# A change to a kernel

A Trainium2 kernel in raw Bass. Each change is traced through the code before it is run; then its result is given, and at the end why.

## The inputs

From the reference program:

~~~python
D_MODEL = 1024
BATCH = 1
SEQ = 256
DEPTH = 2
GRID_W = 64
CTX_LEN = 256
EPS = 1e-6
N_MOD = 6
HEAD_DIM = 64
N_Q_HEADS = 8
N_KV_HEADS = 2
Q_PER_KV = N_Q_HEADS // N_KV_HEADS
WINDOW = 128
ATTN_BLOCK = 128
BAND = 3 * ATTN_BLOCK
ROPE_BASE = 10000.0
FNET_GROUPS = 4
FNET_GROUP_DIM = 128
FNET_WIDTH = FNET_GROUPS * FNET_GROUP_DIM
HYENA_WIDTH = 512
HYENA_ORDER = 2
SHORT_CONV = 3
FILTER_EMB = 33
FILTER_BANDS = (FILTER_EMB - 1) // 2
FILTER_HIDDEN = 64
DECAY_TARGET = 1e-2
FAST_DECAY_PCT = 0.3
SLOW_DECAY_PCT = 1.5
ATTN_WIDTH = N_Q_HEADS * HEAD_DIM
KV_WIDTH = N_KV_HEADS * HEAD_DIM
N_BRANCHES = 3
Q_OFF = 0
K_OFF = Q_OFF + ATTN_WIDTH
V_OFF = K_OFF + KV_WIDTH
F_OFF = V_OFF + KV_WIDTH
H_OFF = F_OFF + FNET_WIDTH
G_OFF = H_OFF + (HYENA_ORDER + 1) * HYENA_WIDTH
IN_WIDTH = G_OFF + N_BRANCHES * D_MODEL
N_EXPERTS = 16
N_GROUPS = 4
EXPERTS_PER_GROUP = N_EXPERTS // N_GROUPS
TOP_K = 2
EXPERT_FF = 1024
EXPERT_BLOCK = 128
~~~

The reference program's inputs, by name, type and shape:

~~~text
x: float32 [1, 256, 1024]
c: float32 [1, 1024]
ctx: float32 [1, 256, 1024]
c_ctx: float32 [1024]
w_mod: float32 [2, 1024, 6144]
b_mod: float32 [2, 6144]
norm_mix: float32 [2, 1024]
norm_ffn: float32 [2, 1024]
w_in: float32 [2, 1024, 5888]
attn_sink: float32 [2, 8]
conv_w: float32 [2, 3, 1536]
conv_b: float32 [2, 1536]
filt_w1: float32 [2, 33, 64]
filt_b1: float32 [2, 64]
filt_freq: float32 [2, 64]
filt_w2: float32 [2, 64, 64]
filt_b2: float32 [2, 64]
filt_w3: float32 [2, 64, 2048]
hyena_bias: float32 [2, 2, 512]
w_branch_attn: float32 [2, 512, 1024]
w_branch_fnet: float32 [2, 512, 1024]
w_branch_hyena: float32 [2, 512, 1024]
w_out: float32 [2, 1024, 1024]
w_router: float32 [1024, 16]
b_router: float32 [16]
w_exp_gate: float32 [2, 16, 1024, 1024]
w_exp_up: float32 [2, 16, 1024, 1024]
w_exp_down: float32 [2, 16, 1024, 1024]
norm_final: float32 [1024]
~~~

## The kernel

This version passes the check below. Parts that the changes do not touch are left out, as marked.

~~~python
from contextlib import ExitStack
import concourse.bass as bass
from concourse import mybir
F32 = mybir.dt.float32
F32R = mybir.dt.float32r
I32 = mybir.dt.int32
ALU = mybir.AluOpType
ACT = mybir.ActivationFunctionType
AX = mybir.AxisListType
P = 128
D = 1024
KB = D // P
SEQ = 256
DEPTH = 2
HD = 64
NH = 8
NKV = 2
NE = 16
EPS = 1e-6
HY = 512
CH = 512
SLOT = KB * CH
HALF = SLOT // 2
N_RAW, N_SPLIT = 6, 3
PER_EXPERT = 12
PER_LAYER = PER_EXPERT * NE
W_OFF = {"q": 0, "kv": 512, "f": 768, "v": 1280, "x1": 1792, "x2": 2304, "ga": 2816, "gf": 3840, "gh": 4864}
ROWS_PER_PART = 64
OVER_BLOCKS = [3, 1]
MAGIC = 12582912.0
TWO_PI = (6.28125, 0.0019350051879882812, 3.019915981956753e-07)
INV_2PI = 0.15915494309189535
PI = 3.1415925
C_ID, C_TRI, C_ONE = 0, 128, 256
C_DFT = 384
C_INV = C_DFT + 2 * 6 * P
C_ROPE = C_INV + 4 * SEQ
C_MASK = C_ROPE + 2 * 4 * HD
C_EXP = C_MASK + 2 * 512
C_END = C_EXP + 64
FR0, FR1, FI0, FI1, FIZ, FRN = range(6)
def tokens_of(l):
    return [0, 1, 2, 3] if l < DEPTH - 1 else [0, 1]
def plan_jobs(l):
    T = tokens_of(l)
    S = list(range(len(T) // 2))
    out = []
    def job(who, *name):
        out.append((name, who))
    for tb in range(4):
        for half in range(2):
# ... lines 52 to 97 left out
        for half in range(2):
# ... lines 99 to 103 left out
        for half in range(2):
# ... lines 105 to 109 left out
def filter_jobs(l, g):
    taps = [[("f3", l, o, d, tt) for d in range(2) for tt in range(2)] for o in range(2)]
    spec = [[("fk", l, o, b) for b in range(5)] for o in range(2)]
    return [[("fl", l, 1)], [("fl", l, 2)], taps[0], [("fn", l, 0)], spec[0] + taps[1], [("fn", l, 1)], spec[1]][g]
OPENING = []
# ... lines 115 to 119 left out
def hybrid_kernel(nc, A, out):
# ... lines 121 to 127 left out
    DONE = {n: i + 1 for i, n in enumerate(order)}
# ... lines 129 to 132 left out
    def w_in(l, name, n, cols):
        o = W_OFF[name] + n * CH
        return A["w_in"][l, :, o:o + cols].rearrange("(k p) n -> p k n", p=P)
# ... lines 136 to 164 left out
    with ctx:
        def sb(name, shape, dt=F32):
            return ctx.enter_context(nc.sbuf_tensor(name, shape, dt))
        def sem(name):
            return ctx.enter_context(nc.semaphore(name))
        bank = [ctx.enter_context(nc.psum_tensor(f"bank{i}", [P, 512], F32)) for i in range(8)]
        ring_at = -(-nc.sbuf_base // 32) * 32
        ring = sb("ring", [P, 6 * SLOT])
# ... lines 173 to 180 left out
        ident = const[:, C_ID:C_ID + P]
# ... lines 182 to 188 left out
        M = 3 * SLOT
        def lent(a, n):
            return ring[:, M + a:M + a + n]
# ... lines 192 to 221 left out
        PT = work[:, 2048:3072].rearrange("p (i k n) -> p i k n", i=2, k=4)
# ... lines 223 to 240 left out
        xs = mixed[:, 0:2048].rearrange("p (i n) -> p i n", i=2)
        silu = mixed[:, 4096:5120].rearrange("p (i n) -> p i n", i=2)
        hexp = mixed[:, 5120:6144].rearrange("p (i n) -> p i n", i=2)
        hT_flat = hT[:, :, :].rearrange("p k n -> p (k n)")
        ys = work[:, 2048:4096].rearrange("p (i n) -> p i n", i=2)
        over_xT = work[:, 0:1024].rearrange("p (k n) -> p k n", k=KB)
        over_hT = hT_flat[:, 0:1024].rearrange("p (k n) -> p k n", k=KB)
        def parts(name, shape, at):
            return nc.alloc_sbuf_tensor_at(name, shape, F32R, offset=at)
        w_hi = parts("w_hi", [P, N_SPLIT, 4, CH], ring_at + 4 * M)
        w_lo = parts("w_lo", [P, N_SPLIT, 4, CH], ring_at + 4 * (M + N_SPLIT * HALF))
        hexpT_hi = parts("hexpT_hi", [P, 2, KB, P], hT_at)
        hexpT_lo = parts("hexpT_lo", [P, 2, KB, P], hT_at + 4 * 2048)
        xsT_hi = parts("xsT_hi", [P, 2, KB, P], mixed_at + 4 * 2048)
        xsT_lo = parts("xsT_lo", [P, 2, KB, P], work_at)
# ... lines 256 to 277 left out
        spec_dram = nc.dram_tensor("spec_dram", (DEPTH, P, 2 * 5 * HY), F32, kind="Internal").ap()
        mod_dram = nc.dram_tensor("mod_dram", (DEPTH, 2, 6, D), F32, kind="Internal").ap()
        hp_dram = nc.dram_tensor("hp_dram", (DEPTH * 2, SEQ + 2, 3 * HY), F32, kind="Internal").ap()
        ys_dram = nc.dram_tensor("ys_dram", (P * NE, D), F32, kind="Internal").ap()
        ys_over = [nc.dram_tensor(f"ys_over{l}", (P * NE * OVER_BLOCKS[l], D), F32, kind="Internal").ap()
                   for l in range(DEPTH)]
        h2_of = [nc.dram_tensor(f"h2_dram{l}", (P * len(tokens_of(l)), D), F32, kind="Internal").ap() for l in range(DEPTH)]
        row_tok_of = [nc.dram_tensor(f"row_tok{l}", (P * ROWS_PER_PART, 1), I32, kind="Internal").ap()
                      for l in range(DEPTH)]
        slot_loaded = [sem(f"slot_loaded{i}") for i in range(6)]
# ... lines 288 to 331 left out
        xt_mm = sem("xt_mm")
        xt_hi = sem("xt_hi")
        xt_lo = sem("xt_lo")
        hi_done = sem("hi_done")
        lo_done = sem("lo_done")
        w_used = sem("w_used")
        silu_done = sem("silu_done")
        h_done = sem("h_done")
        ht_mm = sem("ht_mm")
        ht_hi = sem("ht_hi")
        ht_lo = sem("ht_lo")
        ys_took = sem("ys_took")
# ... lines 344 to 354 left out
        T_BEFORE = [0, 4]
        ROWS_AT = {(0, 0): 0, (0, 1): 4, (1, 0): 8, (1, 1): 12}
        N_SMALL = 16 * 11
        def expert_w(l, name, e, n, rows=slice(0, D)):
            w = A[name]
            if isinstance(e, int):
                return w[l, e, rows, n * CH:(n + 1) * CH].rearrange("(k p) n -> p k n", p=P)
            return w[l, bass.ds(e, 1), rows, n * CH:(n + 1) * CH].rearrange("o (k p) n -> p (o k) n", p=P)
        def slot(s, cols=CH):
            return ring[:, s * SLOT:s * SLOT + KB * cols].rearrange("p (k n) -> p k n", k=KB)
        def raw(i):
            return ring[:, i * HALF:(i + 1) * HALF].rearrange("p (k n) -> p k n", k=4)
        EXPERT_CHUNKS = (("w_exp_gate", 0), ("w_exp_up", 0), ("w_exp_gate", 1), ("w_exp_up", 1),
                         ("w_exp_down", 0), ("w_exp_down", 1))
        def ready_at(e, p):
            if isinstance(e, int):
                p = p - 8 if e == NE else p
                return (PER_EXPERT * e - 4 if e else 0) + p + 1
            return e * PER_EXPERT + (p - 3)
        def position(e, p):
            if isinstance(e, int) and e == 0:
                return p
            return (p + 2 - (8 if isinstance(e, int) and e == NE else 0)) % N_RAW
        def turns(e):
            return 8 if isinstance(e, int) and e == 0 else PER_EXPERT
        @block.sync
        def _(sp):
            sp.dma_start(const[:, :], A["k_const"]).then_inc(const_loaded, 16)
            owner = [None] * 3
            def wait_slot(s):
                if owner[s] is not None:
                    sp.wait_ge(owner[s][0], owner[s][1])
            def conv_loads(l, c):
                T = tokens_of(l)
                i = 3 * T_BEFORE[l] + c * len(T)
                for b in range(2):
                    sp.wait_ge(hp_stored[b], 16 * (i + len(T)) // 2)
                if c > 0:
                    sp.wait_ge(conv_done, i)
                sp.dma_start(conv_w[:, 0:3, :], A["conv_w"][l, :, c * HY:(c + 1) * HY].partition_broadcast(P))\
                    .then_inc(convw_loaded, 16)
                sp.dma_start(conv_w[:, 3, :], A["conv_b"][l, c * HY:(c + 1) * HY].partition_broadcast(P))\
                    .then_inc(convw_loaded, 16)
                for tb in T:
                    if i >= 2:
                        sp.wait_ge(conv_done, i - 1)
                    for j in range(3):
                        r = (tb % 2) * P + j
                        sp.dma_start(stage[:, i % 2, j, :], hp_dram[2 * l + tb // 2, r:r + P, c * HY:(c + 1) * HY])\
                            .then_inc(stage_loaded[i % 2], 16)
                    i += 1
            n = 0
            for l in range(DEPTH):
                until = layer_start[l + 1] if l + 1 < DEPTH else len(mix)
                while n < until:
# ... lines 410 to 414 left out
                    else:
                        dst = slot(s, src.shape[-1])
                    sp.dma_start(dst, src).then_inc(slot_loaded[2 * s], 16)
                    owner[s] = (mm_done, DONE[last])
                    n += 1
                    if key[0] == "in" and key[2] in ("kv", "q", "f"):
                        conv_loads(key[1], ("kv", "q", "f").index(key[2]))
                def load(e, p):
                    name, half = EXPERT_CHUNKS[p // 2]
                    i = position(e, p) % N_RAW
                    if isinstance(e, int) and e == 0 and p < N_RAW:
                        wait_slot(i // 2)
                    else:
                        sp.wait_ge(lo_done, ready_at(e, p) + (l * PER_LAYER - N_RAW))
                    rows = slice(p % 2 * 512, p % 2 * 512 + 512)
                    sp.dma_start(raw(i), expert_w(l, name, e if p < 8 else e - 1, half, rows)).then_inc(slot_loaded[i], 16)
                def turn(e):
                    for p in range(turns(e)):
                        load(e, p)
# ... lines 434 to 441 left out
                o = over[l]
                sp.wait_ge(idx_ready, 2 * l + 2)
                busiest = sp.value_load(most[0:1, 0:1], min_val=0, max_val=512)
                with sp.If(busiest > P):
                    sp.wait_ge(w_used, (l + 1) * PER_LAYER)
                    def load_all(e, done):
                        if done is not None:
                            sp.wait_ge(o["d"], done)
                        for c, (name, half) in enumerate(EXPERT_CHUNKS):
                            sp.dma_start(slot(c), expert_w(l, name, e, half)).then_inc(o["w"], 16)
                    load_all(0, None)
                    with sp.Fori(1, NE) as e:
                        load_all(e, e)
                    if OVER_BLOCKS[l] > 1:
                        with sp.Fori(1, OVER_BLOCKS[l]) as b:
                            with sp.Fori(0, NE) as e:
                                load_all(e, b * NE + e)
                    sp.wait_ge(o["d"], NE * OVER_BLOCKS[l])
            sp.wait_ge(final_ready, 1)
            sp.dma_start(out[0, 0:P, :], final_rows[:, 0, :]).then_inc(out_stored, 16)
            sp.wait_ge(final_ready, 2)
            sp.dma_start(out[0, P:2 * P, :], final_rows[:, 1, :]).then_inc(out_stored, 16)
            sp.wait_ge(out_stored, 32)
        @block.gpsimd
        def _(pool):
# ... lines 467 to 479 left out
            for dst, src in small:
                pool.dma_start(dst, src).then_inc(small_loaded, 16)
            pool.dma_start(fcol[:, :, 1], A["filt_freq"].rearrange("l h -> h l")).then_inc(filt_loaded, 16)
            pool.dma_start(fcol[:, :, 2], A["filt_b2"].rearrange("l h -> h l")).then_inc(filt_loaded, 16)
# ... lines 484 to 491 left out
            for l in range(DEPTH):
                if l > 0:
                    pool.wait_ge(dve_took, TAKEN[("f3", l - 1, 1, 1, 1)])
                for dst, src in ((w1, A["filt_w1"][l]), (w2, A["filt_w2"][l]), (w3, A["filt_w3"][l]),
                                 (feats, A["k_feats"]), (decay, A["k_decay"].rearrange("p (i n) -> p i n", i=3))):
                    pool.dma_start(dst, src).then_inc(filt_loaded, 16)
                for o in range(2):
                    pool.wait_ge(dve_took, TAKEN[("fk", l, o, 4)])
# ... lines 500 to 506 left out
            def rows_of(l, j):
                return mod_dram[l, :, j, :].partition_broadcast(P)
            for l in range(DEPTH):
                T = tokens_of(l)
# ... lines 511 to 594 left out
        def _(act):
            took = [0]
            def take(name):
                assert taker[name] == "act" and TAKEN[name] == took[0] + 1, name
                took[0] += 1
                act.wait_ge(mm_done, DONE[name])
                return bank[(DONE[name] - 1) % 8]
# ... lines 602 to 614 left out
            def root(ph, nt):
                act.wait_ge(var_ready, ph + 1)
                nc.scalar.activation(stat[:, 2, 0:nt], stat[:, 1, 0:nt], ACT.Sqrt).then_inc(root_ready, 1)
            def transposed(l, ph, tbs):
                for tb in tbs:
                    for half in range(2):
                        b = take(("hT", l, ph, tb, half))
                        nc.scalar.activation(hT[:, 4 * half:4 * half + 4, tb * P:(tb + 1) * P],
                                             b[:, :].rearrange("p (k n) -> p k n", k=4), ACT.Copy)\
                            .then_inc(act_took, 1)
            for l in range(DEPTH):
                T = tokens_of(l)
# ... lines 627 to 647 left out
                for tb in T:
                    b = take(("qT", l, tb))
                    nc.scalar.activation(qT[:, :, tb * P:(tb + 1) * P], b[:, :].rearrange("p (j n) -> p j n", j=4),
                                         ACT.Copy).then_inc(act_took, 1)
                for s in range(len(T) // 2):
                    for g in range(5):
                        if g < 4:
                            b = take(("fp", l, s, g))
                            nc.scalar.activation(pq[:, g % 2, :], b[:, :], ACT.Copy).then_inc(act_took, 1)
                        if g > 0:
                            b = take(("fy", l, s, g - 1))
# ... lines 659 to 662 left out
                for i in range(len(heads) + 3):
# ... lines 664 to 677 left out
                    if 2 <= i < len(heads) + 2:
# ... lines 679 to 681 left out
                        nc.scalar.activation(PT[:, i % 2, 0:nk, :], b[:, 0:nk * P].rearrange("p (k n) -> p k n", k=nk),
                                             ACT.Copy).then_inc(act_took, 1)
                    if i >= 3 and heads[i - 3][1] == NH - 1 and heads[i - 3][0] > 0:
                        tb = heads[i - 3][0] - 1
                        b = take(("yaT", l, tb))
                        nc.scalar.activation(yaT[:, :, tb * P:(tb + 1) * P], b[:, :].rearrange("p (j n) -> p j n", j=4),
                                             ACT.Copy).then_inc(act_took, 1)
                b = take(("yaT", l, T[-1]))
                nc.scalar.activation(yaT[:, :, T[-1] * P:(T[-1] + 1) * P], b[:, :].rearrange("p (j n) -> p j n", j=4),
                                     ACT.Copy).then_inc(act_took, 1)
                for tb in T:
                    b = take(("yhT", l, tb))
                    nc.scalar.activation(yhT[:, :, tb * P:(tb + 1) * P], b[:, :].rearrange("p (j n) -> p j n", j=4),
                                         ACT.Copy).then_inc(act_took, 1)
                seq = [(br, n, tb) for br in range(3) for n in range(2) for tb in T]
                for i, key in enumerate(seq):
# ... lines 698 to 714 left out
                def high(e, p):
                    pos = position(e, p)
                    i = pos % N_RAW
                    if isinstance(e, int):
                        n = ready_at(e, p) - 1
                        act.wait_ge(slot_loaded[i], 16 * (loaded[i] + n // N_RAW + 1))
                    else:
                        act.wait_ge(slot_loaded[i], e * 32 + 16 * (loaded[i] + (p - 4 - i) // N_RAW + 1))
                    if isinstance(e, int) and ready_at(e, p) <= N_SPLIT:
                        act.wait_ge(dve_took, TAKEN[("o", l, 1, T[-1])])
                    else:
                        act.wait_ge(w_used, ready_at(e, p) + (Wb - N_SPLIT))
                    nc.scalar.activation(w_hi[:, pos % N_SPLIT, :, :], raw(i), ACT.Copy).then_inc(hi_done, 1)
                def take_xs(e, par):
                    for half in range(2):
                        act.wait_ge(xt_mm, e * 2 + (2 * Lb + half + 1))
                        nc.scalar.activation(xsT_hi[:, par, 4 * half:4 * half + 4, :],
                                             bank[2 + half][:, :].rearrange("p (k n) -> p k n", k=4), ACT.Copy)\
                            .then_inc(xt_hi, 1)
                def gate(e, n):
                    act.wait_ge(w_used, ready_at(e, 4 * n + 1) + Wb)
                    if not (isinstance(e, int) and e + Lb == 0):
                        act.wait_ge(h_done, e * 2 + (2 * Lb - 2 + n + 1))
                    nc.scalar.activation(silu[:, n, :], bank[2 + 2 * n][:, :], ACT.Silu).then_inc(silu_done, 1)
                def expert(e, par):
                    for p in range(turns(e)):
                        if p + 2 < turns(e):
                            high(e, p + 2)
                        else:
                            high_next(e, p + 2 - turns(e))
                        if p in (2, 6):
                            gate(e, p // 4)
                        if p == min(9, turns(e) - 1):
                            for half in range(2):
                                act.wait_ge(ht_mm, e * 2 + (2 * Lb + half + 1))
                                nc.scalar.activation(hexpT_hi[:, par, 4 * half:4 * half + 4, :],
                                                     bank[6 + half][:, :].rearrange("p (k n) -> p k n", k=4), ACT.Copy)\
                                    .then_inc(ht_hi, 1)
                            if not (isinstance(e, int) and e == NE - 1):
                                take_xs(e + 1, 1 - par)
                def high_next(e, p):
                    if isinstance(e, int) and e == NE - 1:
                        high(NE, 8 + p)
                    else:
                        high(e + 1, p)
# ... lines 760 to 792 left out
        def _(dve):
            steps = [0]
            took = [0]
            def link(ins):
                steps[0] += 1
                ins.then_inc(dve_step, 1)
                dve.wait_ge(dve_step, steps[0])
            def take(name):
                assert taker[name] == "dve" and TAKEN[name] == took[0] + 1, name
                took[0] += 1
                dve.wait_ge(mm_done, DONE[name])
                return bank[(DONE[name] - 1) % 8]
            def TT(o, a, b, op):
                return nc.vector.tensor_tensor(o, a, b, op)
            dve.wait_ge(small_loaded, N_SMALL)
            def modulation(l, c):
                take_row = take(("mod", l, c))
                row = mod_rows[l][:, c * CH:(c + 1) * CH]
                TT(row, take_row[0:2, :], row, ALU.add).then_inc(dve_took, 1)
                dve.wait_ge(dve_took, took[0])
                if c in (2, 3, 8, 9):
                    link(nc.vector.scalar_tensor_tensor(out=row, in0=row, scalar=1.0,
                                                        in1=norm_rows[:, l, c // 6, (c % 2) * CH:(c % 2 + 1) * CH],
                                                        op0=ALU.add, op1=ALU.mult))
# ... lines 817 to 846 left out
            def tap_norm(l, o):
                b = take(("fn", l, o))
                nc.vector.reciprocal(rnorm, b[:, :]).then_inc(dve_took, 1)
                dve.wait_ge(dve_took, took[0])
            def tap_spectra(l, o):
                if l:
                    dve.wait_ge(spec_stored, 16 * (o + 1))
                for k in range(5):
                    b = take(("fk", l, o, k))
                    TT(spectra[:, o, k, :], b[:, :], rnorm, ALU.mult).then_inc(dve_took, 1)
                    dve.wait_ge(dve_took, took[0])
            def filter_step(l, g):
                if g < 2:
                    hidden_layer(l, g)
                elif g == 2:
                    taps(l, 0)
                elif g in (3, 5):
                    tap_norm(l, g // 4)
                elif g == 4:
                    tap_spectra(l, 0)
                    taps(l, 1)
                else:
                    tap_spectra(l, 1)
# ... lines 870 to 884 left out
            def norm(l, p, tbs):
                ph = 2 * l + p
                inverse_rms(ph, tbs)
                dve.wait_ge(ab_loaded, 32 * (ph + 1))
                for k, tb in enumerate(tbs):
                    if k >= 2:
                        dve.wait_ge(mm_done, DONE[("hT", l, p, tbs[k - 2], 1)])
                        if p == 1:
                            dve.wait_ge(h2_stored[k % 2], 16 * (T_BEFORE[l] // 2 + k // 2))
                    link(nc.vector.scalar_tensor_tensor(out=hrow[:, k % 2, :], in0=x[:, tb, :], scalar=stat[:, 3, k:k + 1],
                                                        in1=A_bc[:, tb // 2, :], op0=ALU.mult, op1=ALU.mult))
                    TT(hrow[:, k % 2, :], hrow[:, k % 2, :], B_bc[:, tb // 2, :], ALU.add).then_inc(rows_ready, 1)
# ... lines 897 to 916 left out
            for l in range(DEPTH):
                T = tokens_of(l)
# ... lines 919 to 962 left out
                def finish_block(tb, i):
                    n = T_BEFORE[l] + i
                    dve.wait_ge(sink_exp, n + 1)
                    dve.wait_ge(exp_done, NH * (n + 1))
                    link(TT(att[:, i % 2, 5, :], att[:, i % 2, 2, :], att[:, i % 2, 4, :], ALU.add))
                    link(nc.vector.reciprocal(att[:, i % 2, 5, :], att[:, i % 2, 5, :]))
                    dve.wait_ge(dve_took, took[0])
                    y3 = ya[:, i % 2, :].rearrange("p (h d) -> p h d", h=NH)
                    TT(y3, y3, att[:, i % 2, 5, :].unsqueeze(2).broadcast_to([P, NH, HD]), ALU.mult).then_inc(ya_ready, 1)
# ... lines 972 to 1060 left out
                def r(i):
                    return rt[:, i, 0:w16]
                def r4(i):
                    return r(i).rearrange("p (q i) -> p q i", i=4)
                def r16(i):
                    return r(i).rearrange("p (t e) -> p t e", e=NE)
                def beats(val, res, k):
                    for j in range(4):
                        if j < 3:
                            link(TT(res[j][:, :, j + 1:4], val[:, :, j:j + 1].broadcast_to([P, k, 3 - j]),
                                    val[:, :, j + 1:4], ALU.is_ge))
                        if j > 0:
                            link(TT(res[j][:, :, 0:j], val[:, :, j:j + 1].broadcast_to([P, k, j]), val[:, :, 0:j],
                                    ALU.is_gt))
# ... lines 1075 to 1085 left out
                def q4(i):
                    return rt4[:, i, 0:nt * 4].rearrange("p (t g) -> p t g", g=4)
# ... lines 1088 to 1136 left out
                def low(e, p):
                    pos = position(e, p)
                    dve.wait_ge(hi_done, ready_at(e, p) + Wb)
                    TT(w_lo[:, pos % N_SPLIT, :, :], raw(pos % N_RAW), w_hi[:, pos % N_SPLIT, :, :].bitcast(F32),
                       ALU.subtract).then_inc(lo_done, 1)
                def low_next(e, p):
                    if isinstance(e, int) and e == NE - 1:
                        low(NE, 8 + p)
                    else:
                        low(e + 1, p)
                def take_ys(e, par, n):
                    dve.wait_ge(w_used, ready_at(e + 1, 9 + 2 * n) + Wb)
                    if n == 0 and not (isinstance(e, int) and e < 2):
                        dve.wait_ge(ys_stored[par], (e - par) * 8 + 8 * Lb)
                    nc.vector.tensor_copy(ys[:, par, n * CH:(n + 1) * CH], bank[n][:, :]).then_inc(ys_took, 1)
                def hidden(e, n):
                    dve.wait_ge(silu_done, e * 2 + (2 * Lb + n + 1))
                    dve.wait_ge(w_used, ready_at(e, 4 * n + 3) + Wb)
                    if not (isinstance(e, int) and e + Lb == 0):
                        dve.wait_ge(ht_mm, e * 2 + (2 * Lb - 2 + n + 1))
                    TT(hexp[:, n, :], bank[3 + 2 * n][:, :], silu[:, n, :], ALU.mult).then_inc(h_done, 1)
                def low_of(bk, hi, lo, half, par, made, out_sem, v):
                    dve.wait_ge(made, v)
                    part = slice(4 * half, 4 * half + 4)
                    TT(lo[:, par, part, :], bk[:, :].rearrange("p (k n) -> p k n", k=4),
                       hi[:, par, part, :].bitcast(F32), ALU.subtract).then_inc(out_sem, 1)
                def low_xs(e, par):
                    for half in range(2):
                        low_of(bank[2 + half], xsT_hi, xsT_lo, half, par, xt_hi, xt_lo, e * 2 + (2 * Lb + half + 1))
                def expert(e, par):
                    for p in range(turns(e)):
                        if p + 2 < turns(e):
                            low(e, p + 2)
                        else:
                            low_next(e, p + 2 - turns(e))
                        if p == 1 and not (isinstance(e, int) and e < 2):
                            take_ys(e - 2, par, 1)
                        if p == 4:
                            hidden(e, 0)
                        if p == min(8, turns(e) - 1):
                            hidden(e, 1)
                        if p == min(9, turns(e) - 1):
                            for half in range(2):
                                low_of(bank[6 + half], hexpT_hi, hexpT_lo, half, par, ht_hi, ht_lo,
                                       e * 2 + (2 * Lb + half + 1))
                            if not (isinstance(e, int) and e == NE - 1):
                                low_xs(e + 1, 1 - par)
                        if p == 10:
                            take_ys(e - 1, 1 - par, 0)
                low_xs(0, 0)
                low(0, 0)
                low(0, 1)
# ... lines 1189 to 1192 left out
                    expert(i * 2 + 1, 1)
                expert(NE - 2, 0)
                expert(NE - 1, 1)
                low(NE, 10)
                low(NE, 11)
                take_ys(NE - 2, 0, 1)
                take_ys(NE - 1, 1, 0)
                take_ys(NE - 1, 1, 1)
                o = over[l]
                dve.wait_ge(idx_ready, 2 * l + 2)
                busiest = dve.value_load(most[0:1, 0:1], min_val=0, max_val=512)
                with dve.If(busiest > P):
                    dve.wait_ge(ys_stored[0], 8 * (Lb + NE))
                    with dve.Fori(0, OVER_BLOCKS[l] * NE) as k:
                        dve.wait_ge(o["s"], k + 1)
# ... lines 1208 to 1211 left out
                        for n in range(2):
                            t = nc.vector.tensor_copy(ys[:, 0, n * CH:(n + 1) * CH], bank[n][:, :])
                        t.then_inc(o["ys"], 1)
                dve.wait_ge(g_loaded, 16 * (2 * l + 2))
                dve.wait_ge(got_ready, l + 1)
# ... lines 1217 to 1231 left out
        def _(pe):
            at = [0]
            def begin(*name):
                i = at[0]
                assert order[i] == name, (order[i], name)
                if i >= 8:
                    old = order[i - 8]
                    pe.wait_ge(act_took if taker[old] == "act" else dve_took, TAKEN[old])
                at[0] += 1
                return bank[i % 8]
            def mm(o, a, b, first, last):
                return nc.tensor.matmul(o, a, b, start=first, stop=last)
            def wait_chunk(key):
                s, v = slot_at[key]
                pe.wait_ge(slot_loaded[2 * s], v)
                return s
            def turn(dst, src, n):
                for j in range(n):
                    ins = nc.tensor.transpose(dst[:, j * P:(j + 1) * P], src[:, j * P:(j + 1) * P], ident)
                return ins
            pe.wait_ge(const_loaded, 16)
            pe.wait_ge(c_ready, 1)
            def modulation(l, c):
                w = slot(wait_chunk(("mod", l, c)))
                b = begin("mod", l, c)
                for k in range(KB):
                    ins = mm(b[0:2, :], c_act[:, k, :], w[:, k, :], k == 0, k == KB - 1)
                ins.then_inc(mm_done, 1)
            def taps(l, o):
                pe.wait_ge(sin_out, 2 * l + 2)
                for d in range(2):
                    for tt in range(2):
                        b = begin("f3", l, o, d, tt)
                        mm(b[:, :], hid[0:64, 3, tt * P:(tt + 1) * P],
                           w3[:, (2 * o + d) * HY:(2 * o + d + 1) * HY], True, True).then_inc(mm_done, 1)
            def tap_norm(l, o):
                pe.wait_ge(abs_ready, 8 * l + 4 * o + 4)
                b = begin("fn", l, o)
                for i in range(4):
                    ins = mm(b[:, :], ones, filt_abs[:, i // 2, i % 2, :], i == 0, i == 3)
                ins.then_inc(mm_done, 1)
            def tap_spectra(l, o):
                pe.wait_ge(pm_ready, 2 * l + o + 1)
                for k, (blk, sign) in enumerate(((FR0, 0), (FR1, 0), (FIZ, 1), (FI1, 1), (FRN, 0))):
                    b = begin("fk", l, o, k)
                    for tt in range(2):
                        ins = mm(b[:, :], dft[:, tt, blk, :], filt_pm[:, sign, tt, :], tt == 0, tt == 1)
                    ins.then_inc(mm_done, 1)
# ... lines 1280 to 1299 left out
            for l in range(DEPTH):
                T = tokens_of(l)
                nt = len(T)
                Lb = NE * l
                def turn_rows(p, tbs):
                    for k, tb in enumerate(tbs):
                        pe.wait_ge(rows_ready, ROWS_AT[l, p] + k + 1)
                        for half in range(2):
                            b = begin("hT", l, p, tb, half)
                            turn(b, hrow[:, k % 2, half * 512:(half + 1) * 512], 4).then_inc(mm_done, 1)
                def project(key, tb, name, cols=CH):
                    s, _ = slot_at[key]
                    w = slot(s, cols)
                    b = begin(*name)
                    for k in range(KB):
                        ins = mm(b[:, 0:cols], hT[:, k, tb * P:(tb + 1) * P], w[:, k, :], k == 0, k == KB - 1)
                    ins.then_inc(mm_done, 1)
# ... lines 1317 to 1360 left out
                def turn_ya(k):
                    pe.wait_ge(ya_ready, T_BEFORE[l] + k + 1)
                    b = begin("yaT", l, T[k])
                    turn(b, ya[:, k % 2, :], 4).then_inc(mm_done, 1)
# ... lines 1365 to 1407 left out
                for k, tb in enumerate(T):
                    pe.wait_ge(y_ready, 2 * T_BEFORE[l] + nt + k + 1)
                    b = begin("yhT", l, tb)
                    turn(b, z[:, tb, 0, :], 4).then_inc(mm_done, 1)
                pe.wait_ge(act_took, TAKEN[("yhT", l, T[-1])])
                for br in range(3):
# ... lines 1414 to 1425 left out
                for k, tb in enumerate(T):
                    pe.wait_ge(merged_ready, 2 * T_BEFORE[l] + nt + k + 1)
                    for half in range(2):
                        b = begin("mT", l, tb, half)
                        turn(b, merged[:, tb, half * 512:(half + 1) * 512], 4).then_inc(mm_done, 1)
                for n in range(2):
                    wait_chunk(("o", l, n))
# ... lines 1433 to 1454 left out
                def turn_xs(e, par):
                    if isinstance(e, int):
                        pe.wait_ge(xs_loaded[par], 8 * Lb + 16 * (e // 2 + 1))
                    else:
                        pe.wait_ge(xs_loaded[par], (e - par) * 8 + (8 * Lb + 16))
                    if not (isinstance(e, int) and e == 0):
                        pe.wait_ge(h_done, e * 2 + (2 * Lb - 1))
                    for half in range(2):
                        turn(bank[2 + half], xs[:, par, half * 512:(half + 1) * 512], 4).then_inc(xt_mm, 1)
                def product(bk, hi, lo, e, p, par):
                    pe.wait_ge(lo_done, ready_at(e, p) + Wb)
                    i = position(e, p) % N_SPLIT
                    for k in range(4):
                        kk = 4 * (p % 2) + k
                        first = p % 2 == 0 and k == 0
                        mm(bk[:, :], hi[:, par, kk, :], w_hi[:, i, k, :], first, False)
                        mm(bk[:, :], hi[:, par, kk, :], w_lo[:, i, k, :], False, False)
                        ins = mm(bk[:, :], lo[:, par, kk, :], w_hi[:, i, k, :], False, p % 2 == 1 and k == 3)
                    ins.then_inc(w_used, 1)
                def gate_up(e, par):
                    pe.wait_ge(xt_lo, e * 2 + (2 * Lb + 2))
                    for p in range(8):
                        if p == 4 and not (isinstance(e, int) and e == 0):
                            pe.wait_ge(h_done, e * 2 + 2 * Lb)
                        product(bank[2 + p // 2], xsT_hi, xsT_lo, e, p, par)
                def down(e, par, n):
                    pe.wait_ge(ht_lo, e * 2 + (2 * Lb + 2))
                    if not (isinstance(e, int) and e + Lb == 0):
                        pe.wait_ge(ys_took, e * 2 + (2 * Lb - 2 + n + 1))
                    for p in (8 + 2 * n, 9 + 2 * n):
                        product(bank[n], hexpT_hi, hexpT_lo, e + 1, p, par)
                def turn_h(e):
                    for half in range(2):
                        pe.wait_ge(h_done, e * 2 + (2 * Lb + half + 1))
                        if not (isinstance(e, int) and e == 0):
                            pe.wait_ge(ht_lo, e * 2 + (2 * Lb - 2 + half + 1))
                        turn(bank[6 + half], hexp[:, half, :], 4).then_inc(ht_mm, 1)
                turn_xs(0, 0)
                gate_up(0, 0)
                turn_h(0)
                turn_xs(1, 1)
                def expert(e, par, last=False):
                    gate_up(e, par)
                    down(e - 1, 1 - par, 0)
                    turn_h(e)
                    if not last:
                        turn_xs(e + 1, 1 - par)
                    down(e - 1, 1 - par, 1)
# ... lines 1503 to 1509 left out
                down(NE - 1, 1, 1)
                pe.wait_ge(ys_took, 2 * (Lb + NE))
                o = over[l]
                pe.wait_ge(idx_ready, 2 * l + 2)
                busiest = pe.value_load(most[0:1, 0:1], min_val=0, max_val=512)
                with pe.If(busiest > P):
                    with pe.Fori(0, OVER_BLOCKS[l] * NE) as k:
                        pe.wait_ge(o["xs"], k * 16 + 16)
                        for half in range(2):
                            t = turn(bank[2 + half], xs[:, 0, half * 512:(half + 1) * 512], 4)
# ... lines 1520 to 1534 left out
                        t.then_inc(o["d"], 1)
                    pe.wait_ge(o["ys"], OVER_BLOCKS[l] * NE)
_INS = ['x', 'c', 'ctx', 'c_ctx', 'w_mod', 'b_mod', 'norm_mix', 'norm_ffn', 'w_in', 'attn_sink', 'conv_w', 'conv_b',
        'filt_w1', 'filt_b1', 'filt_freq', 'filt_w2', 'filt_b2', 'filt_w3', 'hyena_bias', 'w_branch_attn',
        'w_branch_fnet', 'w_branch_hyena', 'w_out', 'w_router', 'b_router', 'w_exp_gate', 'w_exp_up', 'w_exp_down',
        'norm_final']
def _constants():
# ... lines 1542 to 1570 left out
    for half, pos in ((0, t // 64), (1, t % 64)):
# ... lines 1572 to 1580 left out
    const[:, C_EXP:C_END] = np.tile(np.arange(16), 4)[None]
# ... lines 1582 to 1588 left out
    pos = np.arange(256, dtype=f32)
# ... lines 1590 to 1602 left out
def kernel(**inputs):
# ... lines 1604 to 1609 left out
    for name in _INS:
        a = _np.ascontiguousarray(inputs[name])
        arrays[f"in_{name}_dram"] = a
        aps[name] = nc.dram_tensor(f"in_{name}_dram", a.shape, _mybir.dt.from_np(a.dtype), kind="ExternalInput").ap()
    for name, a in _constants().items():
        arrays[f"in_{name}_dram"] = a
        aps[name] = nc.dram_tensor(f"in_{name}_dram", a.shape, _mybir.dt.from_np(a.dtype), kind="ExternalInput").ap()
    out = nc.dram_tensor("out_0_dram", (1, SEQ, D), _mybir.dt.float32, kind="ExternalOutput").ap()
# ... lines 1618 to 1621 left out
~~~

## The check

Each version is built for the chip and then run in the instruction-level simulator with its race detector on. The run must end, and the outputs must be finite and agree with the reference within bounds. A version can fail by a data race, a semaphore race, a deadlock, NaN or inf, wrong values, a read of memory that it has not written, or a refusal by the build. The simulator fills memory that was never written with NaN and refuses most reads of bytes that still belong to an earlier tile.

## Change 1, to the kernel above

~~~diff
--- before.py
+++ after.py
@@ -247,8 +247,8 @@
         over_hT = hT_flat[:, 0:1024].rearrange("p (k n) -> p k n", k=KB)
         def parts(name, shape, at):
             return nc.alloc_sbuf_tensor_at(name, shape, F32R, offset=at)
-        w_hi = parts("w_hi", [P, N_SPLIT, 4, CH], ring_at + 4 * M)
-        w_lo = parts("w_lo", [P, N_SPLIT, 4, CH], ring_at + 4 * (M + N_SPLIT * HALF))
+        w_hi = parts("w_hi", [P, N_SPLIT, HALF], ring_at + 4 * M)
+        w_lo = parts("w_lo", [P, N_SPLIT, HALF], ring_at + 4 * (M + N_SPLIT * HALF))
         hexpT_hi = parts("hexpT_hi", [P, 2, KB, P], hT_at)
         hexpT_lo = parts("hexpT_lo", [P, 2, KB, P], hT_at + 4 * 2048)
         xsT_hi = parts("xsT_hi", [P, 2, KB, P], mixed_at + 4 * 2048)
@@ -355,17 +355,23 @@
         T_BEFORE = [0, 4]
         ROWS_AT = {(0, 0): 0, (0, 1): 4, (1, 0): 8, (1, 1): 12}
         N_SMALL = 16 * 11
-        def expert_w(l, name, e, n, rows=slice(0, D)):
+        def expert_w(l, name, e, n):
             w = A[name]
             if isinstance(e, int):
-                return w[l, e, rows, n * CH:(n + 1) * CH].rearrange("(k p) n -> p k n", p=P)
-            return w[l, bass.ds(e, 1), rows, n * CH:(n + 1) * CH].rearrange("o (k p) n -> p (o k) n", p=P)
+                return w[l, e, :, n * CH:(n + 1) * CH].rearrange("(k p) n -> p k n", p=P)
+            return w[l, bass.ds(e, 1), :, n * CH:(n + 1) * CH].rearrange("o (k p) n -> p (o k) n", p=P)
         def slot(s, cols=CH):
             return ring[:, s * SLOT:s * SLOT + KB * cols].rearrange("p (k n) -> p k n", k=KB)
+        def quarter_w(l, name, e, q):
+            rows = slice(2 * P * q, 2 * P * (q + 1))
+            if isinstance(e, int):
+                return A[name][l, e, rows, :].rearrange("(p k) n -> p (k n)", k=2)
+            return A[name][l, bass.ds(e, 1), rows, :].rearrange("o (p k) n -> p (o k n)", k=2)
         def raw(i):
-            return ring[:, i * HALF:(i + 1) * HALF].rearrange("p (k n) -> p k n", k=4)
+            return ring[:, i * HALF:(i + 1) * HALF]
         EXPERT_CHUNKS = (("w_exp_gate", 0), ("w_exp_up", 0), ("w_exp_gate", 1), ("w_exp_up", 1),
                          ("w_exp_down", 0), ("w_exp_down", 1))
+        EXPERT_W = ("w_exp_gate", "w_exp_up", "w_exp_down")
         def ready_at(e, p):
             if isinstance(e, int):
                 p = p - 8 if e == NE else p
@@ -420,14 +426,13 @@
                     if key[0] == "in" and key[2] in ("kv", "q", "f"):
                         conv_loads(key[1], ("kv", "q", "f").index(key[2]))
                 def load(e, p):
-                    name, half = EXPERT_CHUNKS[p // 2]
                     i = position(e, p) % N_RAW
                     if isinstance(e, int) and e == 0 and p < N_RAW:
                         wait_slot(i // 2)
                     else:
                         sp.wait_ge(lo_done, ready_at(e, p) + (l * PER_LAYER - N_RAW))
-                    rows = slice(p % 2 * 512, p % 2 * 512 + 512)
-                    sp.dma_start(raw(i), expert_w(l, name, e if p < 8 else e - 1, half, rows)).then_inc(slot_loaded[i], 16)
+                    sp.dma_start(raw(i), quarter_w(l, EXPERT_W[p // 4], e if p < 8 else e - 1, p % 4))\
+                        .then_inc(slot_loaded[i], 16)
                 def turn(e):
                     for p in range(turns(e)):
                         load(e, p)
@@ -724,26 +729,27 @@
                         act.wait_ge(dve_took, TAKEN[("o", l, 1, T[-1])])
                     else:
                         act.wait_ge(w_used, ready_at(e, p) + (Wb - N_SPLIT))
-                    nc.scalar.activation(w_hi[:, pos % N_SPLIT, :, :], raw(i), ACT.Copy).then_inc(hi_done, 1)
+                    nc.scalar.activation(w_hi[:, pos % N_SPLIT, :], raw(i), ACT.Copy).then_inc(hi_done, 1)
                 def take_xs(e, par):
                     for half in range(2):
                         act.wait_ge(xt_mm, e * 2 + (2 * Lb + half + 1))
                         nc.scalar.activation(xsT_hi[:, par, 4 * half:4 * half + 4, :],
                                              bank[2 + half][:, :].rearrange("p (k n) -> p k n", k=4), ACT.Copy)\
                             .then_inc(xt_hi, 1)
-                def gate(e, n):
-                    act.wait_ge(w_used, ready_at(e, 4 * n + 1) + Wb)
+                def gate(e):
+                    act.wait_ge(w_used, ready_at(e, 3) + Wb)
                     if not (isinstance(e, int) and e + Lb == 0):
-                        act.wait_ge(h_done, e * 2 + (2 * Lb - 2 + n + 1))
-                    nc.scalar.activation(silu[:, n, :], bank[2 + 2 * n][:, :], ACT.Silu).then_inc(silu_done, 1)
+                        act.wait_ge(h_done, e * 2 + 2 * Lb)
+                    for n in range(2):
+                        nc.scalar.activation(silu[:, n, :], bank[2 + 2 * n][:, :], ACT.Silu).then_inc(silu_done, 1)
                 def expert(e, par):
                     for p in range(turns(e)):
                         if p + 2 < turns(e):
                             high(e, p + 2)
                         else:
                             high_next(e, p + 2 - turns(e))
-                        if p in (2, 6):
-                            gate(e, p // 4)
+                        if p == 4:
+                            gate(e)
                         if p == min(9, turns(e) - 1):
                             for half in range(2):
                                 act.wait_ge(ht_mm, e * 2 + (2 * Lb + half + 1))
@@ -1137,24 +1143,26 @@
                 def low(e, p):
                     pos = position(e, p)
                     dve.wait_ge(hi_done, ready_at(e, p) + Wb)
-                    TT(w_lo[:, pos % N_SPLIT, :, :], raw(pos % N_RAW), w_hi[:, pos % N_SPLIT, :, :].bitcast(F32),
+                    TT(w_lo[:, pos % N_SPLIT, :], raw(pos % N_RAW), w_hi[:, pos % N_SPLIT, :].bitcast(F32),
                        ALU.subtract).then_inc(lo_done, 1)
                 def low_next(e, p):
                     if isinstance(e, int) and e == NE - 1:
                         low(NE, 8 + p)
                     else:
                         low(e + 1, p)
-                def take_ys(e, par, n):
-                    dve.wait_ge(w_used, ready_at(e + 1, 9 + 2 * n) + Wb)
-                    if n == 0 and not (isinstance(e, int) and e < 2):
+                def take_ys(e, par):
+                    dve.wait_ge(w_used, ready_at(e + 1, 11) + Wb)
+                    if not (isinstance(e, int) and e < 2):
                         dve.wait_ge(ys_stored[par], (e - par) * 8 + 8 * Lb)
-                    nc.vector.tensor_copy(ys[:, par, n * CH:(n + 1) * CH], bank[n][:, :]).then_inc(ys_took, 1)
-                def hidden(e, n):
-                    dve.wait_ge(silu_done, e * 2 + (2 * Lb + n + 1))
-                    dve.wait_ge(w_used, ready_at(e, 4 * n + 3) + Wb)
+                    for n in range(2):
+                        nc.vector.tensor_copy(ys[:, par, n * CH:(n + 1) * CH], bank[n][:, :]).then_inc(ys_took, 1)
+                def hidden(e):
+                    dve.wait_ge(silu_done, e * 2 + (2 * Lb + 2))
+                    dve.wait_ge(w_used, ready_at(e, 7) + Wb)
                     if not (isinstance(e, int) and e + Lb == 0):
-                        dve.wait_ge(ht_mm, e * 2 + (2 * Lb - 2 + n + 1))
-                    TT(hexp[:, n, :], bank[3 + 2 * n][:, :], silu[:, n, :], ALU.mult).then_inc(h_done, 1)
+                        dve.wait_ge(ht_mm, e * 2 + 2 * Lb)
+                    for n in range(2):
+                        TT(hexp[:, n, :], bank[3 + 2 * n][:, :], silu[:, n, :], ALU.mult).then_inc(h_done, 1)
                 def low_of(bk, hi, lo, half, par, made, out_sem, v):
                     dve.wait_ge(made, v)
                     part = slice(4 * half, 4 * half + 4)
@@ -1170,19 +1178,15 @@
                         else:
                             low_next(e, p + 2 - turns(e))
                         if p == 1 and not (isinstance(e, int) and e < 2):
-                            take_ys(e - 2, par, 1)
-                        if p == 4:
-                            hidden(e, 0)
+                            take_ys(e - 2, par)
                         if p == min(8, turns(e) - 1):
-                            hidden(e, 1)
+                            hidden(e)
                         if p == min(9, turns(e) - 1):
                             for half in range(2):
                                 low_of(bank[6 + half], hexpT_hi, hexpT_lo, half, par, ht_hi, ht_lo,
                                        e * 2 + (2 * Lb + half + 1))
                             if not (isinstance(e, int) and e == NE - 1):
                                 low_xs(e + 1, 1 - par)
-                        if p == 10:
-                            take_ys(e - 1, 1 - par, 0)
                 low_xs(0, 0)
                 low(0, 0)
                 low(0, 1)
@@ -1193,11 +1197,10 @@
                     expert(i * 2 + 1, 1)
                 expert(NE - 2, 0)
                 expert(NE - 1, 1)
+                take_ys(NE - 2, 0)
                 low(NE, 10)
                 low(NE, 11)
-                take_ys(NE - 2, 0, 1)
-                take_ys(NE - 1, 1, 0)
-                take_ys(NE - 1, 1, 1)
+                take_ys(NE - 1, 1)
                 o = over[l]
                 dve.wait_ge(idx_ready, 2 * l + 2)
                 busiest = dve.value_load(most[0:1, 0:1], min_val=0, max_val=512)
@@ -1458,37 +1461,45 @@
                     else:
                         pe.wait_ge(xs_loaded[par], (e - par) * 8 + (8 * Lb + 16))
                     if not (isinstance(e, int) and e == 0):
-                        pe.wait_ge(h_done, e * 2 + (2 * Lb - 1))
+                        pe.wait_ge(h_done, e * 2 + 2 * Lb)
                     for half in range(2):
-                        turn(bank[2 + half], xs[:, par, half * 512:(half + 1) * 512], 4).then_inc(xt_mm, 1)
+                        turn_rows_of(bank[2 + half], xs[:, par, half * 512:(half + 1) * 512]).then_inc(xt_mm, 1)
+                def turn_rows_of(dst, src):
+                    s4 = src.rearrange("p (q i k) -> p q k i", q=2, k=2)
+                    for j in range(4):
+                        ins = nc.tensor.transpose(dst[:, j * P:(j + 1) * P], s4[:, j // 2, j % 2, :], ident)
+                    return ins
                 def product(bk, hi, lo, e, p, par):
                     pe.wait_ge(lo_done, ready_at(e, p) + Wb)
                     i = position(e, p) % N_SPLIT
-                    for k in range(4):
-                        kk = 4 * (p % 2) + k
-                        first = p % 2 == 0 and k == 0
-                        mm(bk[:, :], hi[:, par, kk, :], w_hi[:, i, k, :], first, False)
-                        mm(bk[:, :], hi[:, par, kk, :], w_lo[:, i, k, :], False, False)
-                        ins = mm(bk[:, :], lo[:, par, kk, :], w_hi[:, i, k, :], False, p % 2 == 1 and k == 3)
+                    for k in range(2):
+                        kk = 2 * (p % 4) + k
+                        first = p % 4 == 0 and k == 0
+                        for n in range(2):
+                            cols = slice(k * D + n * CH, k * D + (n + 1) * CH)
+                            mm(bk[n][:, :], hi[:, par, kk, :], w_hi[:, i, cols], first, False)
+                            mm(bk[n][:, :], hi[:, par, kk, :], w_lo[:, i, cols], False, False)
+                        for n in range(2):
+                            cols = slice(k * D + n * CH, k * D + (n + 1) * CH)
+                            ins = mm(bk[n][:, :], lo[:, par, kk, :], w_hi[:, i, cols], False, p % 4 == 3 and k == 1)
                     ins.then_inc(w_used, 1)
                 def gate_up(e, par):
                     pe.wait_ge(xt_lo, e * 2 + (2 * Lb + 2))
                     for p in range(8):
-                        if p == 4 and not (isinstance(e, int) and e == 0):
-                            pe.wait_ge(h_done, e * 2 + 2 * Lb)
-                        product(bank[2 + p // 2], xsT_hi, xsT_lo, e, p, par)
-                def down(e, par, n):
+                        up = p // 4
+                        product((bank[2 + up], bank[4 + up]), xsT_hi, xsT_lo, e, p, par)
+                def down(e, par, part):
                     pe.wait_ge(ht_lo, e * 2 + (2 * Lb + 2))
                     if not (isinstance(e, int) and e + Lb == 0):
-                        pe.wait_ge(ys_took, e * 2 + (2 * Lb - 2 + n + 1))
-                    for p in (8 + 2 * n, 9 + 2 * n):
-                        product(bank[n], hexpT_hi, hexpT_lo, e + 1, p, par)
+                        pe.wait_ge(ys_took, e * 2 + 2 * Lb)
+                    for p in (8 + 2 * part, 9 + 2 * part):
+                        product((bank[0], bank[1]), hexpT_hi, hexpT_lo, e + 1, p, par)
                 def turn_h(e):
                     for half in range(2):
                         pe.wait_ge(h_done, e * 2 + (2 * Lb + half + 1))
                         if not (isinstance(e, int) and e == 0):
                             pe.wait_ge(ht_lo, e * 2 + (2 * Lb - 2 + half + 1))
-                        turn(bank[6 + half], hexp[:, half, :], 4).then_inc(ht_mm, 1)
+                        turn_rows_of(bank[6 + half], hexp[:, half, :]).then_inc(ht_mm, 1)
                 turn_xs(0, 0)
                 gate_up(0, 0)
                 turn_h(0)
~~~

### Trace

1. The hunks in order.
   - `w_hi`/`w_lo` become `[P, 3, 2048]` at the same offsets.
   - `expert_w` loses `rows`, `quarter_w` and `EXPERT_W` are new, and `raw` is flat.
   - `load` takes quarters of 256 rows by all 1024 columns.
   - ACT: `high` is flat; `gate` does both halves at p == 4 (banks 2 and 4, `silu_done`).
   - DVE: `low` is flat; `take_ys` does both halves; `hidden` does both at p == 8; calls move; the tail is reordered.
   - PE: `turn_xs` waits for a larger `h_done`, `turn_rows_of` is new, `product` writes two banks, `gate_up` loses its `h_done` wait, and `down` takes a part.

2. Shapes. HALF = 8·512/2 = 2048, and the old 4·512 is the same byte count, so nothing moves. A quarter is [256, 1024] viewed as `(p k) n -> p (k n)` with k=2, giving [128, 2048], the shape of `raw(i)`. The stride of k is 1024, so (k n) is contiguous and a partition reads 8 KiB. In the register form, `(o k n)` folds in the size-1 `o`. The old `(o k)` folded the same size-1 dim over 512 rows, whose stride did not match `o` either, so this grouping asks nothing new of `o`. `load_all` calls `expert_w(l, name, e, half)`, which fits the shortened signature.

3. Does the contraction index agree on both sides? Weight chunk kk = 2·(p%4)+k holds row 256·(p%4) + 2·partition + k. `turn_rows_of` on half h splits 512 columns as (q=2, i=128, k=2); j takes q=j//2, k=j%2, so block j has column 512h + 256q + 2i + k on partition i. It lands at 4h+j = 2·(2h+q)+k. For h=1, j=3 that is kk=7, rows 768+2i+1; the weight at p%4=3, k=1 gives 768+2i+1. The same map serves `hexp`, whose half n holds hidden columns from 512n. Both match.

4. Is the transpose operand legal? `s4[:, j // 2, j % 2, :]` is [128, 128] with element step 2 in SBUF, partitions in dim 0. The PSUM output stays at unit step. It is fp32, so the skill page's warnings on 1- and 2-byte transposes do not apply.

5. Which chunk is loaded? For e=0, p=0..7 gives gate quarters 0..3, then up 0..3. For e=5, p=8..11 gives `w_exp_down` of expert 4, quarters 0..3. For e=NE, p=8..11 gives expert 15. `ready_at` and `position` are unchanged, so the six raw slots and three split slots keep their waits.

6. Accumulation. `first` is p%4==0 and k==0, issued once per bank as the `w_hi` product; then come `w_lo` and `lo` terms, and stop falls at p%4==3, k==1. Gate uses banks 2 and 4, up uses 3 and 5, down uses 0 and 1. The bank 0/1 groups now stay open across `turn_h` and `turn_xs`, which write 6, 7, 2, 3. The Trainium skill (PSUM) says a first matmul clears bits only in its own bank, so the partial sums stand. `w_used` rides on the final matmul for bank n=1; the TensorE page has matmuls completing in program order, so bank n=0 is finished too.

7. Does losing the `h_done` wait at p == 4 expose bank 4 or 5? Gate now writes bank 4 at p=0. `turn_xs(e)` earlier on PE waits `h_done >= 2e+2Lb`, so `hidden(e-1)` has finished both halves, and it waited for both Silu reads. For e=1 that value is 2+2Lb. For e=0 the first product still waits for `lo_done`, whose `high(0,0)` follows the taking of the `o` jobs and whose `low` follows DVE's earlier takes. Closed by the larger wait.

8. `gate(e)`, e=0: ACT p=4 issues `high(0,6)`, needing `w_used` 7-3=4, then waits for `ready_at(0,3)`=4. Banks 2 and 4 are complete while PE writes 3 and 5. For later e, `h_done >= 2e+2Lb` protects both silu halves. `hidden(e)` waits for two silus, `w_used` at p=7 and both `ht_mm` of e-1, so `hexp` is free. Bank n mapping 2+2n and 3+2n agrees with the products.

9. Does a later `hidden` stall anyone? For e=0 it comes at p=7, after `low(1,1)`; that needs `high(1,1)`, value 10, `w_used` 7, reached by PE at p=6. For e≥1 at p=8, `low(e,10)` needs `high(e,10)`, hence product p=7, which needs no `h_done` of e. PE then does down parts 8 and 9, whose lows came earlier, and `turn_h(e)` after that. No cycle.

10. `take_ys`. At p == 1 of expert e DVE takes e-2 after `low(e,3)`, which needs product (e,0); PE reaches that after `down(e-2, ·, 1)`. The wait `ready_at(e-1, 11)` covers both down banks. PE's `down(e-1)` waits `ys_took >= 2(e-1)+2Lb`, exactly experts through e-2. With e=2: two increments, PE wants 2. With layer 1, e=1: PE wants 32, already reached in layer 0. The store guard `ys_stored[par]` is waited for once before both copies. The final count for expert e-2 is reached at the same p == 1 place as before, so the Pool storer, partly unseen, sees each pair finish there.

11. The tail. `high(NE,11)` has value 192 and needs `w_used` 189, the first product of `down(15)`. That product waits for `ys_took` 30+2Lb, which is `take_ys(14)`. Could DVE sit in `low(NE,11)` before providing it? The diff puts `take_ys(NE - 2, 0)` before `low(NE, 10)`; it waits for `ready_at(15,11)`=188, and lows through `low(NE,9)` are already issued. That knot is open. `take_ys(15)` then waits for 192, and the total is 2(Lb+16).

12. `hexpT[par]` is rewritten by ACT at expert e after `ht_mm` of e, behind `down(e-2)` on PE; `xsT` is likewise behind `gate_up`. Two semaphore increments from one loop stay on one engine with monotone counts, so no wait gains a second producer.

13. Weighing. Lines 434-441, 1189-1192 and 1503-1509 are partly unseen, but the printed calls agree with the new signatures. The riskiest new access is PE writing bank 4 at p=0 of the next expert; it is closed by `pe.wait_ge(h_done, e * 2 + 2 * Lb)` in `turn_xs`. The riskiest ordering, the tail, is closed by the moved `take_ys(NE - 2, 0)`. No fault remains, so the forecast is a pass.

Verdict before the run: it passes the check (chance of passing: 91 in 100).

### Result

The version passed the check.

## Why change 1 passed

A near version deadlocked:

~~~text
DeadlockException: Deadlock detected!
simulate(): machine quiescent with 7 timeline(s) still parked — deadlock:
  Core 0: DVE waits for ACT, ACT waits for PE, PE waits for DVE.
  The program has branches, so an instruction said to be still to come may never run.
  Core 0: DVE is stuck at I-4499 (TensorTensor, kernel.py:812): hi_done (Sem157) is 191 and must be >= 192. ACT I-2101 (Activation, kernel.py:732) would add 1, but ACT is stuck at it; 72 more instructions would add to it.
[cut]
~~~

From that version to this one:

~~~diff
--- before.py
+++ after.py
@@ -1198,7 +1198,7 @@
                 expert(NE - 2, 0)
                 expert(NE - 1, 1)
+                take_ys(NE - 2, 0)
                 low(NE, 10)
                 low(NE, 11)
-                take_ys(NE - 2, 0)
                 take_ys(NE - 1, 1)
                 o = over[l]
~~~

The easiest place to break was the tail of DVE's expert loop. `down` now writes banks 0 and 1 together, so its wait for the previous expert became `pe.wait_ge(ys_took, e * 2 + 2 * Lb)`, which needs both halves copied. In layer 0, `down(15)` therefore wants 30, which `take_ys(NE - 2, 0)` completes.

The near version placed that call after `low(NE, 11)`. There `ready_at(NE, 11)` is 12·16 - 4 + 3 + 1 = 192, so DVE waits for `hi_done` 192. ACT's `high(NE, 11)` waits for `w_used` 192 - 3 = 189, the first product of `down(15)`. PE cannot issue that product before `ys_took` reaches 30, and DVE would supply it only after the wait. The message fits: "hi_done (Sem157) is 191 and must be >= 192", with DVE, ACT and PE in a ring. The part shown prints neither the value that ACT waits for nor PE's instruction; the code gives those links.

In the passing order the copy comes first. It waits for `w_used` `ready_at(15, 11)` = 180 - 4 + 12 = 188. That needs lows only through 188, and `low_next` has already issued up to 190. The rule comes from the code: a wait must not precede, on its own in-order queue, the increment that its chain needs.

The trace in hindsight. The forecast was right. Step 11 decided it: it found the values 192, 189, 30 and 188 and named the moved `take_ys(NE - 2, 0)` as what opens the knot, which is the ring that the near version's message shows. The recount agrees, including step 8's 7 - 3 = 4, step 9's 10 and 7, and step 10's 32 for layer 1. Step 13 left lines 434-441, 1189-1192 and 1503-1509 as an open doubt; the result settles it for the simulator only, and a run on the chip is not run.

To carry over. When a change merges two per-half waits into one that needs both halves, follow the loop's tail by hand: check that the engine that supplies the last increment issues it before any wait of its own that depends, through the other engines, on that increment.
